# A change to a kernel

A Trainium2 kernel in raw Bass for eight cores. Each change is traced through the code before it is run; then its result is given, and at the end why.

## The inputs

From the reference program:

~~~python
D_MODEL = 1024
BATCH = 1
SEQ = 1024
DEPTH = 1
CTX_LEN = 256
GRID_W = 64
MLA_HEADS = 16
QK_NOPE = 64
QK_ROPE = 32
V_DIM = 64
Q_LORA = 256
KV_LORA = 128
ROPE_PAIRS = QK_ROPE // 4
ROPE_BASE = 10000.0
Q_BLOCK = 128
ATTN_SCALE = (QK_NOPE + QK_ROPE) ** -0.5
D_INNER = 2 * D_MODEL
SSM_HEAD_DIM = 64
SSM_HEADS = D_INNER // SSM_HEAD_DIM
SSM_GROUPS = 8
D_STATE = 128
D_CONV = 5
CHUNK = 128
CONV_DIM = D_INNER + 2 * SSM_GROUPS * D_STATE
D_FF = 4 * D_MODEL
N_MOD = 6
EPS = 1e-6
IN_SPLITS = (Q_LORA, KV_LORA, QK_ROPE, D_INNER, CONV_DIM, 2 * SSM_HEADS, D_MODEL, D_MODEL)
D_IN_PROJ = Q_LORA + KV_LORA + QK_ROPE + D_INNER + CONV_DIM + 2 * SSM_HEADS + 2 * D_MODEL
kernel_name = "hybrid_mla_ssd_dit_block"
~~~

The reference program's inputs, by name, type and shape, before any split over the cores:

~~~text
x: float32 [1, 1024, 1024]
c: float32 [1, 1024]
ctx: float32 [1, 256, 1024]
c_ctx: float32 [1024]
norm1_g: float32 [1, 1024]
norm2_g: float32 [1, 1024]
w_mod: float32 [1, 1024, 6144]
b_mod: float32 [1, 6144]
w_in: float32 [1, 1024, 8672]
q_a_g: float32 [1, 256]
w_uq: float32 [1, 256, 1536]
kv_a_g: float32 [1, 128]
w_ukv: float32 [1, 128, 2048]
qk_q_g: float32 [1, 96]
qk_k_g: float32 [1, 96]
conv_w: float32 [1, 5, 4096]
conv_b: float32 [1, 4096]
dt_bias: float32 [1, 2, 32]
a_log: float32 [1, 2, 32]
d_skip: float32 [1, 2, 32]
ssm_norm_g: float32 [1, 2048]
w_proj_a: float32 [1, 1024, 1024]
w_proj_b: float32 [1, 2048, 1024]
w_out: float32 [1, 1024, 1024]
w_mlp1: float32 [1, 1024, 4096]
w_mlp2: float32 [1, 4096, 1024]
~~~

## The kernel

This version passes the check below. Parts that the changes do not touch are left out, as marked.

~~~python
from contextlib import ExitStack
import numpy as np
import concourse.bass as bass
from concourse import mybir
F32 = mybir.dt.float32
F32R = mybir.dt.float32r
ALU = mybir.AluOpType
ACT = mybir.ActivationFunctionType
AX_X = mybir.AxisListType.X
CORES = 8
P = 128
D = 1024
KD = D // P
NLAT, NCTX = 1024, 256
NTOK = NLAT + NCTX
LT, CT = NLAT // P, NCTX // P
NT = LT + CT
OWN = CT
# ... lines 19 to 24 stand in the diff
QL, KVL = 256, 128
DI = 2 * D
SH, GROUPS, DS = 32, 8, 128
R = SH // GROUPS
HP = DI // SH
GC = DI // GROUPS
TAPS = 5
PAD = TAPS // 2
# ... lines 33 to 40 left out
COL_C = COL_B + GROUPS * DS
COL_DT = COL_C + GROUPS * DS
COL_GA = COL_DT + 2 * SH
# ... lines 44 to 47 left out
K_IDENT, K_MASKS, K_EDGE, K_SCAN = 0, P, 5 * P, 5 * P + 2 * NT * PAD
K_ALL = K_SCAN + NT * 2
def bcast(ap, *shape):
    return ap.to_broadcast([ap.shape[0], *shape])
class Chain:
    def __init__(self, eng, sem):
        self.eng, self.sem, self.n = eng, sem, 0
# ... lines 55 to 65 left out
    def sem(self, name):
        return self.nc.alloc_semaphore(name=name)
def root(pool, step, out, squares, width, minus_half):
    step(pool.tensor_scalar(squares, squares, 1.0 / width, EPS, ALU.mult, ALU.add))
    return pool.tensor_tensor(out, squares, minus_half[:, 0:out.shape[-1]], ALU.pow)
def split(eng, lo, raw, hi):
    return eng.tensor_tensor(lo, raw, hi, ALU.subtract)
# ... lines 73 to 76 left out
RANGES = tuple((t, t + 2) for t in range(0, NT, 2))
# ... lines 78 to 81 left out
def norm_in(k, block, keep, hH, hL, hown, load_more, raw, raw_in):
# ... lines 83 to 85 left out
    with ExitStack() as st:
        sb = lambda n, s, dt=F32: k.sb(st, n, s, dt)
        sem = lambda n: k.sem("n_" + n)
# ... lines 89 to 100 left out
        ps = k.banks(st, "ps_norm")
# ... lines 102 to 131 left out
        def _(pe):
# ... lines 133 to 151 left out
            def turn_rows(b):
                pe.wait_ge(row_ok, b + 1)
                if b == 0:
                    pe.wait_ge(sel_ok, 1)
                for c in range(4):
                    j = 4 * b + c
                    ins = pe.matmul(ps[:, 2, 2 * j:2 * j + 2], mrow[:, b % 2, c * P:(c + 1) * P], sel[:], start=True, stop=True)
                ins.then_inc(mod_turned, 1)
# ... lines 160 to 186 left out
        def _(dve):
# ... lines 188 to 190 left out
            dve.tensor_reduce(sel[:], ident.rearrange("p (j s) -> p s j", j=P // QUAD)[:, 0:2], AX_X, ALU.add).then_inc(sel_ok, 1)
# ... lines 192 to 209 left out
            dve.tensor_tensor(s, s, bcast(n1[:].unsqueeze(2), KD, 2), ALU.mult).then_inc(mod_ok, 1)
# ... lines 211 to 245 left out
        def rounded(act, r):
# ... lines 247 to 250 left out
            if r == own:
                act.activation(hown[:, :, PAD:PAD + P], h[:, :, OWN % 2 * P:(OWN % 2 + 1) * P], ACT.Copy).then_inc(own_ok, 1)
            if r == after:
                c0 = (OWN + 1) % 2 * P
                act.activation(hown[:, :, PAD + P:], h[:, :, c0:c0 + PAD], ACT.Copy).then_inc(own_ok, 1)
            if r == before:
                act.activation(hown[:, :, 0:PAD], h[:, :, 2 * P - PAD:], ACT.Copy).then_inc(own_ok, 1)
            act.activation(hH[:, :, columns(r)], h, ACT.Copy).then_inc(hi_ok, 1)
# ... lines 259 to 276 left out
XW_RING = 4
# ... lines 278 to 281 left out
SEG_ALL = TURN_ALL = (0, 1, 2)
# ... lines 283 to 298 left out
def ssd_params(k, st):
    sb = lambda n, s: k.sb(st, n, s)
    return ([sb(n, [P, 2 * SH]) for n in ("bias", "nega")]
            + [sb("skip2", [P, 2, SH]), sb("conv", [P, GROUPS, 4, TAPS + 1]), sb("gains", [P, GROUPS, 2]), sb("gT", [P, 3]), sb("gr", [P, ROPE])])
# ... lines 303 to 309 left out
def ssd(k, block, norm, params, par_in, keep, hH, hL, hown, cqT, ckvT, kr, uT, raw, raw_in, wH, wL):
    nc, io, last = k.nc, k.io, Handed()
# ... lines 312 to 316 left out
    scan = const[:, K_SCAN:K_ALL]
    N = NT * 2 * SH
    with ExitStack() as st:
        sb = lambda n, s, dt=F32: k.sb(st, n, s, dt)
        sem = lambda n: k.sem("s_" + n)
        xw = sb("xw", [P, XW_RING, 2 * GC])
        tk = sb("tk", [P, NT, GC + DS])
        wc = sb("wc", [P, KD, P])
        ones = sb("ones", [P, P])
        skip = sb("skip", [P, SH])
        W = sb("W", [P, NT, 2, SH])
        DT, EA = (sb(n, [P, 2, SH]) for n in ("DT", "EA"))
        DA = [sb(n, [P, 2, SH], F32R) for n in ("DAH", "DAL")]
# ... lines 330 to 334 left out
        H = sb("H", [P, 2 * GC])
        EC = sb("EC", [P, R * P])
        both = sb("both", [P, 2, R * P])
        sr = [sb(n, [P, 2, R * P], F32R) for n in ("srH", "srL")]
        cbm = ones
        xo = sb("xo_s", [P, GC])
        t1 = sb("t1", [P, 2, GC])
        xd = sb("xd", [P, GC])
        zs = sb("zs", [P, 2, GC])
        u = sb("u", [P, GC])
        ss = sb("ss_s", [P, 3, 2 * NT + 1])
        ssu = sb("ss_u", [P, 3])
        ps = k.banks(st, "ps_ssd")
        v, m, e, l, u_t, dA = (tk[:].rearrange("p t n -> p (t n)")[:, j * N:(j + 1) * N] for j in range(6))
        cs = xw[:].rearrange("p s n -> p (s n)")[:, 0:NT * KV_W].rearrange("p (t n) -> p t n", t=NT)
        cq = xw[:].rearrange("p s n -> p (s n)")[:, NT * KV_W:NT * KV_W + QL]
# ... lines 351 to 353 left out
        junk = t1[:, 0]
        wc_in, rope_in, hi_ok, lo_ok, first_used = sem("wc_in"), sem("rope_in"), sem("hi_ok"), sem("lo_ok"), sem("first_used")
        ring_mm, ring_ev, dt_ev = sem("ring_mm"), sem("ring_ev"), sem("dt_ev")
        turn_mm, turn_ev = sem("turn_mm"), sem("turn_ev")
# ... lines 358 to 364 stand in the diff
        chain_v, chain_a, chain_p = sem("chain_v"), sem("chain_a"), sem("chain_p")
        h = (hH, hL)
        w = (wH, wL)
        def piece(i, k_rows):
            return [t[:, i % FRONT_SPLIT].rearrange("p (k n) -> p k n", k=k_rows) for t in w]
        def wait_piece_used(eng, i):
            if i == 0:
                eng.wait_ge(first_used, 1)
            elif i < SMALL_ITEMS:
                eng.wait_ge(ring_mm, NT)
            elif i < SMALL_ITEMS + CQ_ITEMS:
# ... lines 376 to 379 left out
                    eng.wait_ge(ring_mm, job_of(g, j, len(SEGS) - 1) + 1)
                else:
                    eng.wait_ge(z_mm, g + 1)
        def per_head(ap, n=R):
# ... lines 384 to 389 stand in the diff
        def _(sp):
            def load(i):
                sp.wait_ge(lo_ok, i - FRONT_RAW + 1)
# ... lines 393 to 395 left out
            for g in range(GROUPS):
# ... lines 397 to 406 left out
        def _(pe):
# ... lines 408 to 425 left out
            def small():
                last = len(RANGES) - 1
                for r, (t0, t1) in enumerate(RANGES):
# ... lines 429 to 431 left out
                    for t in (t0, t1 - 1):
                        ring(t)
                        if r < last or t == t0:
                            for a, b in SMALL_PARTS[:2]:
                                small_part(t, a, b)
                        if t == t0 and r < last:
                            norm.turn_pair(r + 1)
                    norm.wait_split(pe, r)
                    if r < last:
# ... lines 441 to 459 left out
            def stream(g, ct, segs=SEG_ALL):
                i = item_of(g, ("xs0", "xs1", "B")[ct])
                pe.wait_ge(lo_ok, i + 1)
                wp = piece(i, KD)
                for seg in segs:
                    tok, width = SEGS[seg]
                    o = ring(job_of(g, ct, seg))
                    for kk in range(KD):
                        for a, b in PARTS:
                            ins = pe.matmul(o[:, 0:width], wp[a][:, kk], h[b][:, kk, tok:tok + width],
                                            start=kk == 0 and (a, b) == PARTS[0], stop=kk == KD - 1 and (a, b) == PARTS[-1])
                    ins.then_inc(ring_mm, 1)
# ... lines 472 to 477 left out
            def z_own(g):
                if g >= 1:
                    pe.wait_ge(z_ev, g)
                    pe.wait_ge(cbm_ok, g)
                for half, what in enumerate(("z0", "z1")):
# ... lines 483 to 485 left out
                    for kk in range(KD // 2):
                        k_all = half * KD // 2 + kk
                        for a, b in PARTS:
                            ins = pe.matmul(ps[:, 3, 0:GC], h[a][:, k_all, OWN * P:(OWN + 1) * P], wp[b][:, kk],
# ... lines 490 to 500 left out
            def decays():
# ... lines 502 to 504 left out
                for d, (end, own) in enumerate(((SLOW, UP), (SUP, LOW))):
                    pe.matmul(ps[:, 6 + d, 0:NT * SH], masks[:, end], three(dA)[:, :, d], start=True, stop=False)
                    pe.matmul(ps[:, 6 + d, 0:NT * SH], ones[:], three(u_t)[:, :, d], start=False, stop=True)
                    pe.matmul(ps[:, 6 + d, NT * SH:(NT + 1) * SH], masks[:, own], three(dA)[:, OWN, d], start=True, stop=True).then_inc(dec_mm, 1)
            def turn_rows(g, ct, cuts=TURN_ALL):
                what = ("xs0", "xs1", "B")[ct]
                pe.wait_ge(xb_ok, 4 * g + ct + 1)
                row = cv[:, (3 * g + ct) % 2]
                for j in cuts:
                    t0, t1_ = TURN_CUTS[j]
                    o = turn_bank(what, g, j)
                    for t in range(t0, t1_):
                        ins = pe.transpose(o[:, (t - t0) * P:(t - t0 + 1) * P], row[:, t * P:(t + 1) * P], ident)
                    ins.then_inc(turn_mm, 1)
            def state(g, begin=0, end=len(STATE_TILES)):
                if g >= 1 and begin == 0:
                    pe.wait_ge(t1_ok, g)
                for n in range(begin, end):
                    t = STATE_TILES[n]
                    if n == 0 or t in (TURN_CUTS[1][0], TURN_CUTS[2][0]):
# ... lines 525 to 547 stand in the diff
            def own_y(g):
                pe.wait_ge(ec_ok, g + 1)
                pe.wait_ge(xo_ok, g + 1)
                for r in range(R):
                    ins = pe.matmul(ps[:, 7, r * P:(r + 1) * P], EC[:, r * P:(r + 1) * P], xo[:, r // 2 * P:(r // 2 + 1) * P], start=True, stop=True)
                ins.then_inc(y_mm, 1)
            def turn_u(g):
# ... lines 555 to 561 left out
            for g in range(GROUPS):
                stream(g, 0, (0, 1))
                if g >= 1:
                    turn_rows(g - 1, 2, (0, 1))
                stream(g, 0, (2,))
                if g >= 1:
                    turn_rows(g - 1, 2, (2,))
                    state(g - 1, 0, STATE_FIRST)
                stream(g, 1, (0,))
                if g >= 1:
                    state(g - 1, STATE_FIRST)
                if g >= 2:
                    turn_u(g - 2)
                stream(g, 1, (1, 2))
# ... lines 576 to 586 stand in the diff
                    z_own(g)
                c_own(g)
                if g >= 1:
                    own_y(g - 1)
                turn_rows(g, 1, (0, 1))
# ... lines 592 to 598 stand in the diff
            def hi(i):
                act.wait_ge(raw_in[i % FRONT_RAW], 16 * (i // FRONT_RAW + 1))
                if i >= FRONT_SPLIT:
                    wait_piece_used(act, i - FRONT_SPLIT)
                act.activation(wH[:, i % FRONT_SPLIT], raw[:, i % FRONT_RAW], ACT.Copy).then_inc(hi_ok, 1)
            def rows_in(g, ct, segs=SEG_ALL):
                for seg in segs:
# ... lines 606 to 610 left out
                    act.activation(pre[:, tok // P:(tok + width) // P, PAD:PAD + P],
                                   ps[:, n % 3, 0:width].rearrange("p (t n) -> p t n", n=P), ACT.Copy).then_inc(ring_ev, 1)
            def c_in(g):
                n = job_of(g, 3)
                act.wait_ge(ring_mm, n + 1)
                if g >= 1:
# ... lines 617 to 626 stand in the diff
                act.activation(row, row, ACT.Silu).then_inc(xb_ok, 1)
            def turned(*job):
                n = TURN[job]
                act.wait_ge(turn_mm, n + 1)
                return ps[:, 4 + n % 2]
            def rows_turned(g, ct, cuts=TURN_ALL):
                what = ("xs0", "xs1", "B")[ct]
                if g == 0 and ct == 0:
                    act.wait_ge(tab_ok, 1)
                if g >= 1 and ct == 0:
                    act.wait_ge(xd_ok, g)
                if g >= 1 and ct == 2:
                    act.wait_ge(st_mm, len(STATE_TILES) * g)
                for j in cuts:
                    t0, t1_ = TURN_CUTS[j]
                    o = turned(what, g, j)
                    act.activation(tk[:, t0:t1_, ct * P:(ct + 1) * P], o[:, 0:(t1_ - t0) * P].rearrange("p (t n) -> p t n", n=P),
                                   ACT.Copy).then_inc(turn_ev, 1)
# ... lines 645 to 650 left out
            def compressed_norm():
                step(act.activation(junk, cq, ACT.Square, accum_out=ss[:, 0, 2 * NT:]))
                for cols, width in ((slice(0, NT), KVL), (slice(NT, 2 * NT), ROPE), (slice(2 * NT, 2 * NT + 1), QL)):
                    step(act.activation(ss[:, 1, cols], ss[:, 0, cols], ACT.Ln, bias=eps[:], scale=1.0 / width))
                act.activation(ss[:, 2], ss[:, 1], ACT.Exp, scale=-0.5).then_inc(rs_c, 1)
            def compressed_out():
                for j in range(3):
                    o = turned("ckv", 0, j)
                    n_kv = min(4, NT - 4 * j)
                    ins = act.activation(ckvT[:, 4 * j * P:(4 * j + n_kv) * P], o[:, 0:n_kv * P], ACT.Copy, scale=gT[:, 2:3])
                    for c in range(4 - n_kv):
                        ins = act.activation(cqT[:, c], o[:, (n_kv + c) * P:(n_kv + c + 1) * P], ACT.Copy, scale=gT[:, c:c + 1])
                    ins.then_inc(turn_ev, 1)
            def tables():
                for d in range(2):
                    act.wait_ge(dec_mm, d + 1)
                    act.activation(W[:, :, d], ps[:, 6 + d, 0:NT * SH].rearrange("p (c h) -> p c h", c=NT), ACT.Exp)
                    act.activation(EA[:, d], ps[:, 6 + d, NT * SH:(NT + 1) * SH], ACT.Exp).then_inc(act_ok, 1)
            def own_decay(g):
                act.wait_ge(seg_mm, g + 1)
                if g >= 1:
                    act.wait_ge(y_mm, g)
                act.activation(EC[:], ps[:, 7], ACT.Exp).then_inc(e_ok, 1)
            def masked(g):
# ... lines 675 to 678 left out
                for part in range(2):
                    for d in range(2):
                        mask = masks[:, (UP, LOW)[d]]
                        for r in range(R):
                            ins = act.activation(sr[part][:, d, r * P:(r + 1) * P], mask, ACT.Copy, scale=DA[part][:, d, g * R + r:g * R + r + 1].bitcast(F32))
                ins.then_inc(sr_ok, 1)
# ... lines 685 to 694 left out
            def z_in(g):
# ... lines 696 to 698 left out
                act.activation(zs[:, g % 2], ps[:, 3, 0:GC], ACT.Silu).then_inc(z_ev, 1)
# ... lines 700 to 722 left out
            act.activation(cq, ps[:, JOB_CQ % 3, 0:QL], ACT.Copy).then_inc(ring_ev, 1)
# ... lines 724 to 730 left out
            for g in range(GROUPS):
# ... lines 732 to 746 left out
                if g >= 2:
                    u_out(g - 2)
                rows_in(g, 1, (1, 2))
# ... lines 750 to 760 stand in the diff
                    hi(item_of(g + 1, "xs0"))
                c_in(g)
                rows_turned(g, 1, (0, 1))
                z_in(g)
                rows_turned(g, 1, (2,))
                if g + 1 < GROUPS:
# ... lines 767 to 773 left out
            last.rows_turned, last.own_decay, last.own_norm, last.u_out, last.state_out = rows_turned, own_decay, own_norm, u_out, state_out
        @block.vector
        def _(dve):
            step = Chain(dve, chain_v)
            four = lambda a: a.rearrange("p (c d h) -> p c d h", c=NT, d=2)
            def small_out(t):
# ... lines 780 to 782 left out
                dve.tensor_tensor(v[:, t * 2 * SH:(t + 1) * 2 * SH], o[:, KV_W:KV_W + 2 * SH], bias[:], ALU.add).then_inc(dt_ev, 1)
            def tables_first():
# ... lines 785 to 792 left out
                dve.tensor_tensor(skip[:], skip2[:, 0], skip2[:, 1], ALU.add)
                dve.wait_ge(act_ok, 2)
                step(dve.tensor_scalar(u_t, e, 1.0, -1.0, ALU.add, ALU.add))
                step(dve.tensor_scalar(v, u_t, 0.0, None, ALU.is_equal))
                step(dve.tensor_tensor(u_t, u_t, v, ALU.add))
                step(dve.reciprocal(u_t, u_t))
                dve.wait_ge(act_ok, 3)
                step(dve.tensor_tensor(l, l, v, ALU.add))
                step(dve.tensor_tensor(l, l, e, ALU.mult))
                step(dve.tensor_tensor(l, l, u_t, ALU.mult))
                step(dve.tensor_tensor(m, l, m, ALU.add))
                step(dve.tensor_tensor(dA.rearrange("p (c h) -> p c h", c=NT), m.rearrange("p (c h) -> p c h", c=NT),
                                       bcast(nega[:].unsqueeze(1), NT, 2 * SH), ALU.mult))
                step(dve.tensor_tensor(per_head(e, 2 * NT), per_head(dA, 2 * NT), bcast(scan.unsqueeze(2), 2 * NT, SH), ALU.mult))
                step(dve.memset(u_t, 0.0))
                total, over = four(e), four(u_t)
                fwd = [t for t in reversed(STATE_TILES)]
                bwd = [t for t in STATE_TILES if t > OWN] + [0, 1]
                for n in range(1, len(STATE_TILES)):
                    for d, order in enumerate((fwd, bwd)):
                        ins = dve.tensor_tensor(over[:, order[n], d], over[:, order[n - 1], d], total[:, order[n - 1], d], ALU.add)
# ... lines 814 to 817 left out
            def compressed_scale():
                dve.wait_ge(rs_c, 1)
                dve.tensor_tensor(cs[:, :, 0:KVL], cs[:, :, 0:KVL], bcast(ss[:, 2, 0:NT].unsqueeze(2), NT, KVL), ALU.mult)
                dve.tensor_scalar(cq, cq, ss[:, 2, 2 * NT:], None, ALU.mult).then_inc(sc_ok, 1)
                step(dve.tensor_tensor(kr[:], cs[:, :, KVL:], bcast(ss[:, 2, NT:2 * NT].unsqueeze(2), NT, ROPE), ALU.mult))
                step(dve.tensor_tensor(kr[:], kr[:], bcast(gr[:].unsqueeze(1), NT, ROPE), ALU.mult))
# ... lines 824 to 826 left out
                for hf in range(2):
                    step(dve.tensor_tensor(halves(kb)[:, :, hf], halves(kr[:, CT:])[:, :, 1 - hf], halves(rope[:, 1])[:, :, hf], ALU.mult))
                step(dve.tensor_tensor(kr[:, CT:], ka, kb, ALU.add))
            def tables_last():
# ... lines 831 to 837 stand in the diff
                    if g >= 1:
                        dve.wait_ge(yo_mm, g)
                    out, tap_at = cvC[:], lambda j: preC[:, j:j + P]
                else:
# ... lines 842 to 848 left out
                cw = conv[:, g, ct]
                step(dve.tensor_scalar(out, tap_at(0), cw[:, 0:1], cw[:, TAPS:TAPS + 1], ALU.mult, ALU.add))
                for tap in range(1, TAPS):
                    ins = dve.scalar_tensor_tensor(out, tap_at(tap), cw[:, tap:tap + 1], out, ALU.mult, ALU.add)
# ... lines 853 to 858 stand in the diff
                    dve.wait_ge(ec_ok, g)
                dve.tensor_copy(cbm[:], ps[:, 3, GC:GC + P]).then_inc(cbm_ok, 1)
            def own_coefficients(g):
                dve.wait_ge(cbm_ok, g + 1)
                dve.wait_ge(e_ok, g + 1)
                dve.wait_ge(mix_ok, g + 1)
                step(dve.tensor_tensor(EC[:], EC[:], both[:, 0], ALU.mult))
                dve.tensor_tensor(per_head(EC[:]), per_head(EC[:]), bcast(cbm[:].unsqueeze(1), R, P), ALU.mult).then_inc(ec_ok, 1)
# ... lines 867 to 869 left out
                for d in range(2):
                    ins = dve.tensor_tensor(per_head(t1[:, d]), per_head(ps[:, 6, d * GC:(d + 1) * GC]),
                                            bcast(EA[:, d, g * R:(g + 1) * R].unsqueeze(2), R, HP), ALU.mult)
                ins.then_inc(t1_ok, 1)
            def own_gated(g):
# ... lines 875 to 879 left out
                dve.tensor_tensor(quads(u[:]), y_cols(ps[:, 7]), quads(xd[:]), ALU.add).then_inc(y_read, 1)
                dve.wait_ge(y_read, g + 1)
                dve.wait_ge(z_ev, g + 1)
                dve.tensor_tensor(u[:], u[:], zs[:, g % 2], ALU.mult).then_inc(u_ok, 1)
            def own_scaled(g):
# ... lines 885 to 901 left out
            dve.memset(pre[:, 1, PAD + P:], 0.0).then_inc(pads, 1)
            tables_first()
            compressed_scale()
# ... lines 905 to 915 stand in the diff
                    own_gated(g - 1)
# ... lines 917 to 923 stand in the diff
            def lo(i):
                pool.wait_ge(hi_ok, i + 1)
                split(pool, wL[:, i % FRONT_SPLIT], raw[:, i % FRONT_RAW], wH[:, i % FRONT_SPLIT]).then_inc(lo_ok, 1)
            def halos(g, ct):
# ... lines 928 to 930 left out
                last, first, n = slice(P, P + PAD), slice(PAD, 2 * PAD), NT - 1
                pool.tensor_tensor(pre[:, CT + 1:, 0:PAD], pre[:, CT:n, last], edge[:, 0, CT + 1:], ALU.mult)
                pool.tensor_tensor(pre[:, CT, 0:PAD], pre[:, n, last], edge[:, 0, CT], ALU.mult)
                pool.tensor_tensor(pre[:, 1, 0:PAD], pre[:, 0, last], edge[:, 0, 1], ALU.mult)
# ... lines 935 to 941 left out
            def weighted(g):
                for j in range(3):
                    pool.wait_ge(turn_ev, TURN["xs1", g, j] + 1)
                pool.wait_ge(tab_ok, 1)
                for n, t in enumerate(STATE_TILES):
# ... lines 947 to 953 stand in the diff
                    ins.then_inc(xw_ok, 1)
            def own_x(g):
                if g >= 1:
                    pool.wait_ge(y_mm, g)
                own = per_head(tk[:, OWN, 0:GC])
                pool.tensor_copy(xo[:], tk[:, OWN, 0:GC]).then_inc(xo_ok, 1)
                if g >= 1:
                    pool.wait_ge(y_read, g)
                pool.tensor_tensor(per_head(xd[:]), own, bcast(skip[:, g * R:(g + 1) * R].unsqueeze(2), R, HP), ALU.mult).then_inc(xd_ok, 1)
            def mixed(g):
                if g >= 1:
                    pool.wait_ge(ec_ok, g)
                for d in range(2):
                    ins = pool.tensor_tensor(per_head(both[:, d]), bcast(DT[:, d, g * R:(g + 1) * R].unsqueeze(2), R, P),
                                             bcast(masks[:, (UP, LOW)[d]].unsqueeze(1), R, P), ALU.mult)
                step(ins)
                pool.tensor_tensor(both[:, 0], both[:, 0], both[:, 1], ALU.add).then_inc(mix_ok, 1)
            def own_sum(g):
                pool.wait_ge(t1_ok, g + 1)
                pool.wait_ge(xd_ok, g + 1)
                step(pool.tensor_tensor(xd[:], xd[:], t1[:, 0], ALU.add))
                pool.tensor_tensor(xd[:], xd[:], t1[:, 1], ALU.add).then_inc(s2_ok, 1)
            def own_root(g):
                pool.wait_ge(usq_ok, g + 1)
                root(pool, step, ssu[:, 1:2], ssu[:, 0:1], GC, keep["minus_half"]).then_inc(rs_ok, 1)
            lo(0)
            lo(1)
            for r in range(1, len(RANGES)):
                norm.root_pair(r)
            for i in range(SMALL_ITEMS, SMALL_ITEMS + CQ_ITEMS + 3):
                lo(i)
            for g in range(GROUPS):
# ... lines 986 to 991 left out
                lo(item_of(g, "z0"))
# ... lines 993 to 995 left out
                lo(item_of(g, "z1"))
# ... lines 997 to 999 left out
                if g + 1 < GROUPS:
                    lo(item_of(g + 1, "xs0"))
                halos_c(g)
                if g + 1 < GROUPS:
                    lo(item_of(g + 1, "xs1"))
                    lo(item_of(g + 1, "B"))
            last.weighted, last.own_x, last.mixed, last.own_sum, last.own_root = weighted, own_x, mixed, own_sum, own_root
        def wait_streams(eng):
            eng.wait_ge(z_mm, GROUPS)
        def wait_ring(eng):
            eng.wait_ge(ring_ev, job_of(GROUPS - 1, 3) + 1 - NT)
        def wait_over(eng):
            eng.wait_ge(turn_ev, TURN["u", GROUPS - 1, 0] + 1)
        def wait_own_x(eng):
            eng.wait_ge(xd_ok, GROUPS)
        last.wait_own_x = wait_own_x
        last.wait_streams, last.wait_ring, last.wait_over = wait_streams, wait_ring, wait_over
# ... lines 1017 to 1029 left out
def pair_jobs(p):
    ahead = [("proj", p + AHEAD, j) for j in range(NT // 2)] if p + AHEAD < PAIRS else [None] * (NT // 2)
    turns = [("turn", p + 1, h, j) for h in range(2) for j in range(3)] if p + 1 < PAIRS else [None] * 6
# ... lines 1033 to 1051 left out
def attention(k, block, mixer, keep, cqT, ckvT, kr, attT, modrows, tail_raw, tail_in):
# ... lines 1053 to 1055 left out
    with ExitStack() as st:
        sb = lambda n, s, dt=F32: k.sb(st, n, s, dt)
        sem = lambda n: k.sem("a_" + n)
# ... lines 1059 to 1078 left out
        ps = k.banks(st, "ps_a")
# ... lines 1080 to 1115 left out
        def _(sp):
            mixer.wait_streams(sp)
# ... lines 1118 to 1122 left out
            mixer.wait_over(sp)
# ... lines 1124 to 1133 left out
        def _(pe):
# ... lines 1135 to 1207 left out
            g = GROUPS - 1
            mixer.wait_ring(pe)
            q_proj(0)
            q_proj(1)
            mixer.own_decays(g)
            mixer.turn_rows(g, 2)
            mixer.state(g, 0, STATE_FIRST)
            q_proj(2)
            mixer.state(g, STATE_FIRST)
            mixer.turn_u(g - 1)
# ... lines 1218 to 1223 stand in the diff
            mixer.own_y(g)
            pe.wait_ge(q_ok, 1)
            for j in range(HEADS // 4):
# ... lines 1227 to 1230 left out
            mixer.turn_u(g)
            for j in range(NT // 2):
                if j == 3:
                    mixer.wait_over(pe)
# ... lines 1235 to 1257 left out
        def projected(eng, copy, p, j, sem_ev):
            o = taken(eng, "proj", p, j).rearrange("p (t n) -> p t n", t=2)
            tiles = slice(2 * j, 2 * j + 2)
# ... lines 1261 to 1267 left out
        def _(act):
            step = Chain(act, chain_a)
            g = GROUPS - 1
            mixer.wait_streams(act)
            def q_out(j):
                act.activation(qv[:, j * 512:(j + 1) * 512], taken(act, "q", j), ACT.Copy).then_inc(ev_a, 1)
            q_out(0)
            q_out(1)
            mixer.rows_turned(g, 2)
            mixer.own_decay(g)
            act.activation(ckv[0][:], ckvT[:], ACT.Copy).then_inc(hi_ok, 1)
            act.wait_ge(wkv_in, 16)
            act.activation(wkv[0][:].rearrange("p a n -> p (a n)"), wkv_raw, ACT.Copy).then_inc(hi_ok, 1)
# ... lines 1281 to 1303 left out
            def q_turned(j):
                o = taken(act, "qturn", j)
                act.activation(QT[0:QKD, 4 * j:4 * j + 4], o[0:QKD].rearrange("p (h n) -> p h n", h=4), ACT.Copy, scale=gT[0:QKD, 0:1]).then_inc(ev_a, 1)
            def key_turned(p, h, j):
                o = taken(act, "turn", p, h, j)
                t0, t1 = SCORE_CUTS[j]
                act.activation(KT[0:QKD, p % 2, h, t0 * P:t1 * P], o[0:QKD, 0:(t1 - t0) * P], ACT.Copy, scale=gT[0:QKD, 1:2]).then_inc(ev_a, 1)
# ... lines 1311 to 1317 left out
            def late_product(n, i):
# ... lines 1319 to 1322 left out
                act.activation(prod[:, i], late[:, x % LATE_RING, 0], ACT.Copy, scale=act_c[:, 2 * i, 0:1]).then_inc(prod_ok, 1)
# ... lines 1324 to 1369 left out
        def _(dve):
            step = Chain(dve, chain_v)
            g = GROUPS - 1
            mixer.wait_streams(dve)
# ... lines 1374 to 1381 left out
            def q_reduce():
# ... lines 1383 to 1385 left out
                dve.tensor_reduce(ssq[:, 0, HEADS:], rows2[:, :, NOPE:], AX_X, ALU.add).then_inc(qred_ok, 1)
            rows = qv.rearrange("p (h x) -> p h x", h=HEADS)
            rot = rows[:, :, NOPE:]
            def q_scale_rotated():
                dve.wait_ge(qrs_ok, 1)
                dve.wait_ge(par_in, 48)
                step(dve.tensor_tensor(rot, rot, bcast(ssq[:, 0, HEADS:].unsqueeze(2), HEADS, ROPE), ALU.mult))
                step(dve.tensor_tensor(rot, rot, bcast(gr[:].unsqueeze(1), HEADS, ROPE), ALU.mult))
            def q_scale():
                dve.tensor_tensor(qa, rot, bcast(rope[:, 0].unsqueeze(1), HEADS, ROPE), ALU.mult)
                halves = lambda a: a.rearrange("p h (x e y) -> p h x e y", x=2, e=2)
                table = rope[:, 1].rearrange("p (x e y) -> p x e y", x=2, e=2)
                for x in range(2):
                    for e in range(2):
                        ins = dve.tensor_tensor(halves(qb)[:, :, x, e], halves(rot)[:, :, x, 1 - e], bcast(table[:, x, e].unsqueeze(1), HEADS, ROPE // 4), ALU.mult)
                step(ins)
                dve.tensor_tensor(rows[:, :, 0:NOPE], rows[:, :, 0:NOPE], bcast(ssq[:, 0, 0:HEADS].unsqueeze(2), HEADS, NOPE), ALU.mult)
                dve.tensor_tensor(rot, qa, qb, ALU.add).then_inc(q_ok, 1)
                dve.wait_ge(q_ok, 1)
            def key_reduce(p):
# ... lines 1406 to 1408 left out
                dve.tensor_reduce(ssk[:, 0], sq[:].rearrange("p (n x) -> p n x", x=NOPE), AX_X, ALU.add).then_inc(red_ok, 1)
# ... lines 1410 to 1427 left out
            def late_product(n, i):
                x = LATE_ITEMS * n + i
                dve.wait_ge(prod_ok, x + 1)
                dve.scalar_tensor_tensor(prod[:, i], late[:, x % LATE_RING, 1], act_c[:, 2 * i + 1, 0:1], prod[:, i], ALU.mult, ALU.add).then_inc(both_ok, 1)
            def late_row(n):
# ... lines 1433 to 1435 left out
                dve.tensor_tensor(modrows[:, n], o, modrows[:, n], ALU.add).then_inc(ev_v, 1)
# ... lines 1437 to 1443 left out
                    if AEMPTY[AJOB[(name, *which)]][0] == "v":
                        mine[name](*which)
            q_reduce()
# ... lines 1447 to 1452 stand in the diff
            key_reduce(1)
            mixer.own_gated(g)
            dve.wait_ge(lo_v, 1)
            dve.memset(vst[:, :, :, 1].rearrange("p s t x -> p (s t) x"), 1.0).then_inc(one_ok, 1)
            mixer.own_scaled(g)
            mixer.wait_own_x(dve)
# ... lines 1459 to 1464 left out
            mixer.wait_over(dve)
# ... lines 1466 to 1494 left out
        def _(pool):
            g = GROUPS - 1
            step = Chain(pool, chain_p)
            mixer.mixed(g)
            mixer.own_root(g - 1)
            mixer.weighted(g)
            mixer.own_x(g)
# ... lines 1502 to 1510 left out
            def key_scale(p):
# ... lines 1512 to 1514 left out
                pool.tensor_tensor(kst[:].rearrange("p t h x -> p (t h) x")[:, :, 0:NOPE], kn[:, p % KN_RING].rearrange("p t h x -> p (t h) x"),
                                   bcast(ssk[:, 1].unsqueeze(2), 2 * NT, NOPE), ALU.mult).then_inc(kst_ok, 1)
            def late_part(n):
                if n >= 1:
                    pool.wait_ge(job_mm, AJOB["late", n - 1] + 1)
                for i in range(1, LATE_ITEMS):
# ... lines 1521 to 1523 left out
                    pool.tensor_tensor(part, prod[:, 0] if i == 1 else part, prod[:, i], ALU.add).then_inc(part_ok, 1)
            pool.wait_ge(qred_ok, 1)
            mixer.wait_own_x(pool)
# ... lines 1527 to 1572 left out
def tail(k, block, mixer, att, keep, hown, uT, attT, modrows, raw_kept, raw_in):
# ... lines 1574 to 1576 left out
    with ExitStack() as st:
        sb = lambda n, s, dt=F32: k.sb(st, n, s, dt)
        sem = lambda n: k.sem("e_" + n)
# ... lines 1580 to 1594 left out
        ps = k.banks(st, "ps_e")
# ... lines 1596 to 1616 left out
        def _(sp):
# ... lines 1618 to 1625 left out
            for half in range(HALVES):
                cols = slice(half * 512, half * 512 + 512)
                sp.wait_ge(out_ok, half + 1)
                sp.dma_start(io["out"][:, cols], x1[:, cols]).then_inc(stored, 16)
# ... lines 1630 to 1709 left out
        def _(act):
            next_hi = 0
            def hi_to(upto):
                nonlocal next_hi
                while next_hi < min(upto, len(TAIL)):
# ... lines 1715 to 1718 left out
                    act.activation(w[:, n % TAIL_SPLIT, 0], raw(n), ACT.Copy).then_inc(hi_ok, 1)
# ... lines 1720 to 1722 left out
            def turned_hi(n, dst, bank):
                act.wait_ge(turned, n + 1)
                act.activation(dst, ps[:, bank].rearrange("p (j n) -> p j n", n=P), ACT.Copy).then_inc(thi, 1)
            def first_hi(x):
# ... lines 1727 to 1730 left out
                if x == 0:
                    att.wait_keys_used(act)
                    act.activation(ho[0][:], hown[:, :, PAD:PAD + P], ACT.Copy).then_inc(st_hi, 1)
# ... lines 1734 to 1739 left out
            mixer.wait_over(act)
            act.activation(at[0][:], attT[:], ACT.Copy).then_inc(st_hi, 1)
            for g, name in enumerate(("ga", "gb")):
                for half in range(HALVES):
# ... lines 1744 to 1746 left out
                    if (name, half) == ("ga", 1):
                        act.activation(uu[0][:], uT[:], ACT.Copy).then_inc(st_hi, 1)
# ... lines 1749 to 1776 left out
        def _(dve):
# ... lines 1778 to 1805 left out
            for half in range(HALVES):
# ... lines 1807 to 1809 left out
                cols = slice(half * 512, half * 512 + 512)
# ... lines 1811 to 1816 left out
            for half in range(HALVES):
                lo_before("wb", half, 7)
                done(dve, "wb", half, 7)
                cols = slice(half * 512, half * 512 + 512)
                step(dve.tensor_tensor(sig[:, 2 + half], ps[:, 6 + half], sig[:, 2 + half], ALU.mult))
                dve.tensor_tensor(mg[:, cols], mg[:, cols], sig[:, 2 + half], ALU.add).then_inc(mg_ok, 1)
# ... lines 1823 to 1827 left out
            for half in range(HALVES):
                lo_before("wo", 0, 3) if half == 0 else lo_to(TAIL["wo", 1, 3] + NORM_AHEAD)
                done(dve, "wo", half, 3)
                cols = slice(half * 512, half * 512 + 512)
                step(dve.tensor_tensor(x1[:, cols], ps[:, 2 + half], gate1[:, cols], ALU.mult))
                dve.tensor_tensor(x1[:, cols], x1[:, cols], xo[:, cols], ALU.add).then_inc(x1_ok, 1)
            for half in range(HALVES):
                cols = slice(half * 512, half * 512 + 512)
# ... lines 1836 to 1838 left out
            for half in range(HALVES):
                cols = slice(half * 512, half * 512 + 512)
                dve.scalar_tensor_tensor(mg[:, cols], mg[:, cols], ss[:, 2:3], shift2[:, cols], ALU.mult, ALU.add).then_inc(xn_ok, 1)
# ... lines 1842 to 1858 left out
            for half in range(HALVES):
                cols = slice(half * 512, half * 512 + 512)
                step(dve.tensor_tensor(mg[:, cols], ps[:, 4 + half], gate2[:, cols], ALU.mult))
                dve.tensor_tensor(x1[:, cols], x1[:, cols], mg[:, cols], ALU.add).then_inc(out_ok, 1)
# ... lines 1863 to 1868 left out
def build(nc, io):
    k = Ctx(nc, io)
    with ExitStack() as top:
# ... lines 1872 to 1878 left out
        with nc.Block() as block:
            with ExitStack() as st:
# ... lines 1881 to 1885 left out
                mixer = ssd(k, block, norm, params, params_in, keep, hH, hL, hown, cqT, ckvT, kr, uT, raw, raw_in, wH, wL)
# ... lines 1887 to 1894 left out
def _constants(core):
# ... lines 1896 to 1901 left out
    scan = np.zeros((NT, 2), np.float32)
# ... lines 1903 to 1907 left out
    flat = np.concatenate([edge.ravel(), scan.ravel()])
# ... lines 1909 to 1976 left out
def program(inputs, nc):
# ... lines 1978 to 1980 left out
    io = {n[3:]: nc.dram_tensor(n, a.shape, F32, kind="ExternalInput").ap() for n, a in maps[0].items()}
    io["out"] = nc.dram_tensor("out_0", (P, D), F32, kind="ExternalOutput").ap()
# ... lines 1983 to 1993 left out
~~~

## The check

Each version is built for the chip and then run in the instruction-level simulator with its race detector on. The run must end, and the outputs must be finite and agree with the reference within bounds. A version can fail by a data race, a semaphore race, a deadlock, NaN or inf, wrong values, a read of memory that it has not written, or a refusal by the build. The simulator fills memory that was never written with NaN and refuses most reads of bytes that still belong to an earlier tile. The race detector takes semaphore waits and drains, with what follows from them, as order. Queue order serves between TensorE's matmuls and transposes, except in the row-tile case below; on another engine it does not order a compute instruction's write after an earlier compute instruction's read, whatever the distance. It also counts as data races, when nothing orders them, two engines on one PSUM bank and 32-partition quadrant, reads included; two matmuls from different row tiles of one tiling mode into one bank and quadrant; and two Pool instructions in which different Q7 cores both read or both write the same 16 partitions, the cores being counted from each operand's start partition. A wait on an engine's compute instruction covers its earlier compute instructions. Most reads of SBUF or PSUM bytes last written under another tensor's name are refused, padding included.

## Change 1, to the kernel above

~~~diff
--- before.py
+++ after.py
@@ -19,6 +19,8 @@
 MIRRORED = CORES // 2
 BACK_ONLY = tuple(range(OWN + 1, OWN + 1 + CORES // 2))
 STATE_TILES = tuple(t for t in range(NT) if t != OWN)
+ONE_WAY = tuple(t for t in STATE_TILES if t > BACK_ONLY[-1])
+BOTH_WAYS = len(STATE_TILES) - len(ONE_WAY)
 HEADS, NOPE, ROPE, VD = 16, 64, 32, 64
 QKD = NOPE + ROPE
 PAIRS = HEADS // 2
@@ -358,7 +360,7 @@
         dve_ok, act_ok, dec_mm, tab_ok, rs_c, sc_ok, ones_ok = (
             sem(n) for n in ("dve_ok", "act_ok", "dec_mm", "tab_ok", "rs_c", "sc_ok", "ones_ok"))
         halo_ok, conv_ok, xb_ok = sem("halo_ok"), sem("conv_ok"), sem("xb_ok")
-        xw_ok, st_mm, xd_ok, xo_ok, mix_ok, sr_ok, h_ok = (sem(n) for n in ("xw_ok", "st_mm", "xd_ok", "xo_ok", "mix_ok", "sr_ok", "h_ok"))
+        xw_ok, st_mm, h_read, xd_ok, xo_ok, mix_ok, sr_ok, h_ok = (sem(n) for n in ("xw_ok", "st_mm", "h_read", "xd_ok", "xo_ok", "mix_ok", "sr_ok", "h_ok"))
         seg_mm, e_ok, cb_mm, cbm_ok, ec_ok = (sem(n) for n in ("seg_mm", "e_ok", "cb_mm", "cbm_ok", "ec_ok"))
         yo_mm, t1_ok, s2_ok, y_mm, y_read, u_ok = (sem(n) for n in ("yo_mm", "t1_ok", "s2_ok", "y_mm", "y_read", "u_ok"))
         usq_ok, rs_ok, un_ok, z_mm, z_ev, pads = sem("usq_ok"), sem("rs_ok"), sem("un_ok"), sem("z_mm"), sem("z_ev"), sem("pads")
@@ -384,6 +386,9 @@
             return ap.rearrange("p (r x) -> p r x", r=n)
         def y_cols(ap):
             return ap.rearrange("p (a q x) -> p a q x", a=R // 2, x=HP)[:, :, 0:4:3]
+        def one_way(t):
+            j = ONE_WAY.index(t)
+            return ps[:, 3, 0:GC] if j == 0 else ps[:, 7, (j - 1) * GC:j * GC]
         def group_heads(tab, g):
             return tab[:, :, g * R:(g + 1) * R]
         @block.sync
@@ -525,23 +530,36 @@
                         j = [a <= t < b for a, b in TURN_CUTS].index(True)
                         pe.wait_ge(turn_ev, TURN["B", g, j] + 1)
                     pe.wait_ge(xw_ok, len(STATE_TILES) * g + n + 1)
-                    lo = GC if t in BACK_ONLY else 0
-                    pe.matmul(ps[:, 6, lo:2 * GC], tk[:, t, GC:], xw[:, (len(STATE_TILES) * g + n) % XW_RING, lo:],
-                              start=n == 0, stop=n == len(STATE_TILES) - 1).then_inc(st_mm, 1)
+                    x = xw[:, (len(STATE_TILES) * g + n) % XW_RING]
+                    if t in ONE_WAY:
+                        if t == ONE_WAY[0]:
+                            pe.wait_ge(z_ev, g + 1)
+                        if t == ONE_WAY[1]:
+                            if g == GROUPS - 1:
+                                pe.wait_ge(e_ok, g + 1)
+                            elif g >= 1:
+                                pe.wait_ge(y_read, g)
+                        pe.matmul(one_way(t), tk[:, t, GC:], x[:, GC:], start=True, stop=True).then_inc(st_mm, 1)
+                    else:
+                        lo = GC if t in BACK_ONLY else 0
+                        pe.matmul(ps[:, 6, lo:2 * GC], tk[:, t, GC:], x[:, lo:], start=n == 0, stop=n == BOTH_WAYS - 1).then_inc(st_mm, 1)
             def own_decays(g):
                 pe.wait_ge(sr_ok, g + 1)
                 if g >= 1:
                     pe.wait_ge(y_read, g)
+                if g < GROUPS - 1:
+                    pe.wait_ge(h_ok, g + 1)
                 for part in range(2):
                     for d in range(2):
                         ins = pe.matmul(ps[:, 7], ends[:, d], sr[part][:, d], start=part == d == 0, stop=part == d == 1)
                 ins.then_inc(seg_mm, 1)
-            def own_states(g):
+            def own_products(g):
                 pe.wait_ge(xb_ok, 4 * g + 4)
+                pe.wait_ge(h_ok, g + 1)
                 if g >= 1:
                     pe.wait_ge(cbm_ok, g)
                 pe.matmul(ps[:, 3, GC:GC + P], cv[:, (3 * g + 2) % 2, OWN * P:(OWN + 1) * P], cvC[:], start=True, stop=True).then_inc(cb_mm, 1)
-                pe.wait_ge(h_ok, g + 1)
+            def own_states(g):
                 for d in range(2):
                     ins = pe.matmul(ps[:, 6, d * GC:(d + 1) * GC], cvC[:], H[:, d * GC:(d + 1) * GC], start=True, stop=True)
                 ins.then_inc(yo_mm, 1)
@@ -576,11 +594,13 @@
                 if g == 0:
                     turn_compressed()
                     decays()
+                turn_rows(g, 0, (0, 1))
+                if g >= 1:
+                    own_products(g - 1)
+                stream(g, 2, (0,))
                 if g >= 1:
                     own_decays(g - 1)
                     own_states(g - 1)
-                turn_rows(g, 0, (0, 1))
-                stream(g, 2, (0,))
                 turn_rows(g, 0, (2,))
                 stream(g, 2, (1, 2))
                 if g == GROUPS - 1:
@@ -592,7 +612,7 @@
                 if g < GROUPS - 1:
                     z_own(g)
                 turn_rows(g, 1, (2,))
-            last.turn_rows, last.state, last.own_decays, last.own_states, last.own_y, last.turn_u = turn_rows, state, own_decays, own_states, own_y, turn_u
+            last.turn_rows, last.state, last.own_decays, last.own_products, last.own_states, last.own_y, last.turn_u = turn_rows, state, own_decays, own_products, own_states, own_y, turn_u
         @block.scalar
         def _(act):
             step = Chain(act, chain_a)
@@ -617,10 +637,10 @@
                     act.wait_ge(conv_ok, 4 * g)
                 act.activation(preC[:], ps[:, n % 3, 0:TPAD], ACT.Copy).then_inc(ring_ev, 1)
             def state_out(g):
-                act.wait_ge(st_mm, len(STATE_TILES) * (g + 1))
+                act.wait_ge(st_mm, len(STATE_TILES) * g + BOTH_WAYS)
                 if g >= 1:
                     act.wait_ge(yo_mm, g)
-                act.activation(H[:], ps[:, 6], ACT.Copy).then_inc(h_ok, 1)
+                act.activation(H[:], ps[:, 6], ACT.Copy).then_inc(h_read, 1)
             def silu(g, ct):
                 act.wait_ge(conv_ok, 4 * g + ct + 1)
                 row = cv[:, (3 * g + ct) % 2] if ct < 3 else cvC[:]
@@ -750,11 +770,11 @@
                 hi(item_of(g, "z1"))
                 if g == 0:
                     tables()
-                if g >= 1:
-                    own_decay(g - 1)
                 rows_turned(g, 0, (0, 1))
                 silu(g, 1)
                 rows_in(g, 2, (0,))
+                if g >= 1:
+                    own_decay(g - 1)
                 rows_turned(g, 0, (2,))
                 rows_in(g, 2, (1, 2))
                 if g + 1 < GROUPS:
@@ -831,7 +851,9 @@
                 dve.wait_ge(act_ok, 5)
                 flat = W[:].rearrange("p c d h -> p (c d h)")
                 step(dve.tensor_tensor(flat, flat, m, ALU.mult))
-                dve.tensor_tensor(per_head(flat, 2 * NT), per_head(flat, 2 * NT), bcast(scan.unsqueeze(2), 2 * NT, SH), ALU.mult).then_inc(tab_ok, 1)
+                step(dve.tensor_tensor(per_head(flat, 2 * NT), per_head(flat, 2 * NT), bcast(scan.unsqueeze(2), 2 * NT, SH), ALU.mult))
+                turns = slice(ONE_WAY[0], ONE_WAY[-1] + 1)
+                dve.tensor_tensor(W[:, turns, 1], W[:, turns, 1], W[:, turns, 0], ALU.add).then_inc(tab_ok, 1)
             def convolve(g, ct):
                 dve.wait_ge(halo_ok, 4 * g + ct + 1)
                 if ct == 3:
@@ -853,6 +875,16 @@
                     if tap < TAPS - 1:
                         step(ins)
                 ins.then_inc(conv_ok, 1)
+            def states_summed(g):
+                dve.wait_ge(st_mm, len(STATE_TILES) * (g + 1))
+                dve.wait_ge(h_read, g + 1)
+                for t in ONE_WAY:
+                    for d in range(2):
+                        cols = slice(d * GC, (d + 1) * GC)
+                        ins = dve.scalar_tensor_tensor(H[:, cols], one_way(t), scan[:, 2 * t + d:2 * t + d + 1], H[:, cols], ALU.mult, ALU.add)
+                    if t != ONE_WAY[-1]:
+                        step(ins)
+                ins.then_inc(h_ok, 1)
             def own_masked(g):
                 dve.wait_ge(cb_mm, g + 1)
                 if g >= 1:
@@ -905,11 +937,12 @@
             for g in range(GROUPS):
                 convolve(g, 0)
                 if g >= 1:
-                    own_masked(g - 1)
+                    states_summed(g - 1)
                 else:
                     tables_last()
                 convolve(g, 1)
                 if g >= 1:
+                    own_masked(g - 1)
                     own_coefficients(g - 1)
                 convolve(g, 2)
                 if g >= 1:
@@ -917,7 +950,7 @@
                 convolve(g, 3)
                 if g >= 1:
                     own_scaled(g - 1)
-            last.own_masked, last.own_coefficients, last.own_gated, last.own_scaled = own_masked, own_coefficients, own_gated, own_scaled
+            last.states_summed, last.own_masked, last.own_coefficients, last.own_gated, last.own_scaled = states_summed, own_masked, own_coefficients, own_gated, own_scaled
         @block.gpsimd
         def _(pool):
             step = Chain(pool, chain_p)
@@ -947,7 +980,7 @@
                     x = len(STATE_TILES) * g + n
                     if x >= XW_RING:
                         pool.wait_ge(st_mm, x - XW_RING + 1)
-                    d0 = 1 if t in BACK_ONLY else 0
+                    d0 = 1 if t in BACK_ONLY + ONE_WAY else 0
                     for d in range(d0, 2):
                         ins = pool.tensor_tensor(per_head(xw[:, x % XW_RING, d * GC:(d + 1) * GC]), per_head(tk[:, t, 0:GC]),
                                                  bcast(W[:, t, d, g * R:(g + 1) * R].unsqueeze(2), R, HP), ALU.mult)
@@ -1218,6 +1251,7 @@
             pe.wait_ge(lo_v, 1)
             for j in range(NT // 2):
                 proj(0, j)
+            mixer.own_products(g)
             mixer.own_states(g)
             for j in range(NT // 2):
                 proj(1, j)
@@ -1447,6 +1481,7 @@
             empty([("proj", 0, j) for j in range(NT // 2)])
             q_scale_rotated()
             key_reduce(0)
+            mixer.states_summed(g)
             mixer.own_masked(g)
             mixer.own_coefficients(g)
             q_scale()
~~~

### Trace

1. The hunks, in order.
 - Constants: `ONE_WAY`, `BOTH_WAYS`.
 - Semaphore `h_read`.
 - `one_way(t)`: views of banks 3 and 7.
 - `state`: the one-way tiles leave bank 6.
 - `own_decays`: a wait on `h_ok`. `own_states` splits into `own_products` (bank 3) and `own_states` (bank 6).
 - PE loop order, `last.*` names.
 - `state_out`: fewer `st_mm`, increments `h_read`.
 - ACT: `own_decay` moves later.
 - `tables_last`: W direction 1 gains direction 0 on the one-way tiles.
 - DVE: `states_summed` added, `own_masked` moves behind `convolve(g, 1)`.
 - Pool `weighted`: `d0`.
 - Attention: PE and DVE calls.

2. Numbers. OWN=2 and NT=10, so BACK_ONLY=(3,4,5,6), STATE_TILES=0,1,3..9 (nine), ONE_WAY=(7,8,9), BOTH_WAYS=6. GC=256. The views are bank 3 columns 0:256, bank 7 columns 0:256 and bank 7 columns 256:512. Each is 1 KiB inside a 2 KiB bank.

3. Bank 6 accumulation. n=0 (t=0) starts over all 512 columns, t=1 adds to all, t=3..6 add to 256:512, and n=5 stops. Tiles 7 to 9 are single start/stop matmuls. The start of t=9 clears the bits of t=8's columns but not its data, and nothing accumulates there afterwards.

4. Is the sum right? Forward needs tiles with scan[t,0]=1, backward those with scan[t,1]=1. With mirroring, own position is at most 3, so slots 3..6 always lie after it, which agrees with BACK_ONLY. Slots 7..9 either wrap or do not, so they serve exactly one direction. W was already multiplied by scan, so W0+W1 is the live one. `states_summed` multiplies by `scan[:, 2 * t + d:...]`, matching the (NT,2) array raveled. The filling lines of scan are left out; flags of 0 and 1 fit its existing use as a mask.

5. W ordering. The scan multiply is now inside `step`, and the new add carries `tab_ok`. `weighted` waits on `tab_ok`. For ONE_WAY, d0=1 fills only xw columns GC onward, and PE reads only `x[:, GC:]`, so no unwritten half is read.

6. Operands of `states_summed`: one PSUM tensor, an SBUF [P,1] scalar, SBUF H in and out, all starting at partition 0. That is legal under the Trainium skill's PSUM page, which allows one PSUM tensor input. For t=7 the d=0 and d=1 writes touch different halves; `step` on d=1 covers both before t=8 reads H. The last t increments `h_ok` on d=1, covering d=0.

7. H. ACT copies bank 6 after `st_mm` 9g+6 and `yo_mm` g, then `h_read` g+1. DVE waits `h_read` g+1, PE waits `h_ok` g+1 in `own_products`, and `own_states` follows on that queue. The next `state_out` waits `yo_mm`, closing the reuse of H.

8. Bank 3, g=1. `z_own(1)` waited `cbm_ok` 1, so `own_masked(0)` has read; ACT reads z, `z_ev` 2. `state(1)` at t=7 waits `z_ev` 2, then writes. DVE reads after `st_mm` 18. `own_products(1)` waits `h_ok` 2 before writing the bank, and `z_own(2)` follows it. For g=7, `z_in(7)` is in the ssd loop and gives `z_ev` 8.

9. Bank 7. g=0: it held the decay tables, read by ACT; `xw_ok` follows `tab_ok`, which follows `act_ok` 5, so the read is ordered. Middle g=3: `y_read` 3 means `own_gated(2)` has read `own_y(2)`. `own_decays(3)` waits `h_ok` 4, after DVE read the partial sums. g=7: `own_decays(7)` comes first in attention, and `state` waits `e_ok` 8, set by ACT's `own_decay(7)` after `rows_turned(7, 2)`, whose transposes precede `state` on PE. `own_y(7)` waits `ec_ok` 8, after `states_summed(7)` on DVE. Ordered at both ends.

10. Deadlock, iteration g=1. PE: stream 0, state(0), rest of stream 1, turn xs0. DVE: convolve(1,0), then `states_summed(0)` needing `st_mm` 9 and `h_read` 1, neither needing later DVE work. PE `own_products(0)` needs `h_ok` 1; then stream(1,2,(0,)), `own_decays`. ACT: silu(1,1) needs convolve(1,1), whose stream is already issued; rows_in(1,2,(0,)), then `own_decay(0)`. PE's stream and ACT's evacuation stand in the same order, so no cycle shows. `state(g)` at t=8 needs `y_read` g from DVE iteration g, earlier than the loop trip that runs it.

11. The moved `own_masked`: what did its `cb_mm` wait protect? `convolve(g, 1)` writes cv slot (3g+1)%2. `own_products(g - 1)` reads slot (3g-1)%2, the same one. For g=1 both are slot 0. Previously `own_masked(0)` waited `cb_mm` 1 before convolve(1,1). Now `states_summed(0)` only waits `st_mm` and `h_read`, and `halo_ok` follows the stream that PE issues before the product. Printed lines therefore do not order this write.

12. The source waits of that branch of `convolve` are in left-out lines 842 to 848, seven lines where cv reuse must be guarded: two transposes back, and possibly `cb_mm`. The ct==3 branch explicitly waits `yo_mm` g for cvC, although the earlier `own_gated(g - 1)` already implies it. An explicit guard for slot reuse is thus plausible here, but not visible. If it waits `cb_mm` g, there is no cycle: the product needs only convolve(g,0) and `states_summed`, both earlier.

13. `cbm` (the ones tile) and EC. `own_masked` waits `ec_ok` of the previous group; `own_coefficients` follows with `cbm_ok`, `e_ok`, `mix_ok`. ACT's later `own_decay` still waits `seg_mm` and `y_mm`. These close on their own waits.

14. Attention. PE now blocks before proj(1) until DVE has done `empty(proj 0)`, `q_scale_rotated`, `key_reduce(0)` and `states_summed(7)`. Those concern q and pair 0, issued earlier on PE. ACT's order there is left out, as are the banks of the proj jobs; bank 3 must stay free during proj(0). No printed line contradicts either.

15. Weighing. Banks 3 and 7, H, W and the accumulation flags close on printed waits. The riskiest access is convolve(g,1)'s write of the cv slot that `own_products(g - 1)` reads; its closing line could only lie in 842 to 848. The printed lines establish no certain fault, and the style of explicit reuse waits leans towards a guard. The forecast is a pass, with a data race on cv as the main alternative and a stall in attention behind it.

Verdict before the run: it passes the check (chance of passing: 64 in 100).

### Result

The version passed the check.

## Why change 1 passed

A near version failed with a data race:

~~~text
PsumBankConflict: PSUM bank conflict (core 0): DVE READ(ps_ssd) and the earlier PE WRITE(ps_ssd) both use PSUM bank 3, partitions 0-31, and nothing orders them: the earlier instruction is PE instruction #842 and engine DVE is only synchronized with PE instructions through #793.
Prior Instruction I-1201 :  PE Matmult wait:S[s_xb_ok]>=4 out=[dt.float32@ps_ssd_set+1792:[[4096, 128], [1, 128]]] in=[dt.float32@cvC_set:[[128, 128], [1, 128]], dt.float32@cv_set+256:[[2560, 128], [1, 128]]] start_tensor_calc=True stop_tensor_calc=True tile_size=(128, 128) tile_position=(0, 0)  update:S[s_cb_mm]++1
[cut]
~~~

From that version to this one:

~~~diff
--- before.py
+++ after.py
@@ -556,9 +556,9 @@
             def own_products(g):
                 pe.wait_ge(xb_ok, 4 * g + 4)
+                pe.wait_ge(h_ok, g + 1)
                 if g >= 1:
                     pe.wait_ge(cbm_ok, g)
                 pe.matmul(ps[:, 3, GC:GC + P], cv[:, (3 * g + 2) % 2, OWN * P:(OWN + 1) * P], cvC[:], start=True, stop=True).then_inc(cb_mm, 1)
             def own_states(g):
-                pe.wait_ge(h_ok, g + 1)
                 for d in range(2):
                     ins = pe.matmul(ps[:, 6, d * GC:(d + 1) * GC], cvC[:], H[:, d * GC:(d + 1) * GC], start=True, stop=True)
@@ -595,7 +595,7 @@
                     turn_compressed()
                     decays()
+                turn_rows(g, 0, (0, 1))
                 if g >= 1:
                     own_products(g - 1)
-                turn_rows(g, 0, (0, 1))
                 stream(g, 2, (0,))
                 if g >= 1:
@@ -939,9 +939,9 @@
                 if g >= 1:
                     states_summed(g - 1)
-                    own_masked(g - 1)
                 else:
                     tables_last()
                 convolve(g, 1)
                 if g >= 1:
+                    own_masked(g - 1)
                     own_coefficients(g - 1)
                 convolve(g, 2)
~~~

The place that could most easily have broken is PSUM bank 3. `one_way(t)` puts tile 7's product in `ps[:, 3, 0:GC]`, which DVE reads in `states_summed`. PE's `own_products` writes `ps[:, 3, GC:GC + P]`. The columns are disjoint, but bank and partitions are the same, and the PSUM page and the check both forbid two engines on one bank and quadrant at once.

In this version `own_products` has `pe.wait_ge(h_ok, g + 1)` ahead of its matmul. `h_ok` is incremented by the last DVE instruction of `states_summed`, so the read is over before PE writes.

The near version had that wait only behind the product, in `own_decays` (not changed between the two) and in `own_states`. Its message names a Matmult with `S[s_xb_ok]>=4`, output at offset 1792 = 3·512 + 256, and an update of `s_cb_mm`. That is `own_products(0)`, PE #842. DVE was synchronized only through #793, likely the last instruction covered by the `st_mm` wait in `states_summed`. The part of the message shown does not print the DVE instruction. The other printed DVE read of bank 3, in `own_masked`, waits for `cb_mm`, which #842 itself increments, so the unordered read is `states_summed(0)`'s read of `one_way(7)`. Its `st_mm` and `h_read` waits do not cover the later product.

The rule comes from the PSUM page and the message, the order from the code.

The trace in hindsight. The forecast was right. Step 8 decided it: `own_products(1)` waits `h_ok` 2 before writing bank 3. 

Step 15 calls the cv slot the riskiest access. The near version failed on bank 3 instead, which step 8 had closed.

Steps 11 and 12 rest on left-out lines. The pass shows that the cv reuse is ordered in the simulator, but not by which line. Step 4 guessed the mirroring and the contents of `scan`; the pass supports the values for these inputs. Step 14's unseen ACT order and proj banks cause neither a stall nor a conflict in this run. The main alternative of step 15, a race on cv, is not present in the passing version as simulated. Chip behaviour: not run.

To carry over. When a partial result is parked in unused columns of a PSUM bank for another engine to read, check that every later matmul into any column of that bank and quadrant is ordered against the read: either it waits for the reader's completion before it issues, not merely before a later use of the result, or the reader's own wait covers that matmul.
